# A change to a kernel

A Trainium2 kernel in raw Bass. Each change is traced through the code before it is run; then its result is given, and at the end why.

## The inputs

From the reference program:

~~~python
D_MODEL = 1024
BATCH = 1
SEQ = 512
DEPTH = 1
DEC_BATCH = 8
DEC_SEQ = 1
PAST_LEN = 4096
PAGE_SIZE = 128
PLE_DIM = 256
N_HEADS = 16
QK_NOPE = 64
QK_ROPE = 32
V_HEAD = 64
Q_LORA = 384
KV_LORA = 256
ROPE_THETA = 10000.0
ATTN_SCALE = (QK_NOPE + QK_ROPE) ** -0.5
Q_BLOCK = 128
C_CONV = 512
CONV_WIDTH = 31
CONV_STATE = CONV_WIDTH - 1
N_GROUPS = 4
EXPERTS_PER_GROUP = 8
N_EXPERTS = N_GROUPS * EXPERTS_PER_GROUP
TOP_K = 2
D_EXPERT = 256
MOE_BLOCK = 128
DN_ALPHA = (2 * DEPTH) ** 0.25
DN_BETA = (8 * DEPTH) ** -0.25
LN_EPS = 1e-5
RMS_EPS = 1e-6
NEG_INF = -1e30
OFF_KV = Q_LORA
OFF_KR = OFF_KV + KV_LORA
OFF_CONV = OFF_KR + QK_ROPE
OFF_GA = OFF_CONV + 2 * C_CONV
OFF_GB = OFF_GA + D_MODEL
D_IN = OFF_GB + D_MODEL
IN_OFFSETS = (OFF_KV, OFF_KR, OFF_CONV, OFF_GA, OFF_GB)
kernel_name = "hybrid_conv_mla_hiermoe_deepnorm_step"
~~~

The reference program's inputs, by name, type and shape:

~~~text
x_prompt: float32 [1, 512, 1024]
x_sample: float32 [8, 1, 1024]
cache_ckv: float32 [1, 320, 128, 256]
cache_krope: float32 [1, 320, 128, 32]
state_conv: float32 [1, 8, 30, 512]
page_table: int32 [8, 32]
p_prompt: float32 [1, 1, 512, 256]
p_sample: float32 [1, 8, 1, 256]
w_in: float32 [1, 1024, 3744]
q_norm_g: float32 [1, 384]
w_uq: float32 [1, 384, 1536]
kv_norm_g: float32 [1, 256]
w_uk: float32 [1, 256, 16, 64]
w_uv: float32 [1, 256, 16, 64]
w_o_attn: float32 [1, 1024, 1024]
w_dw: float32 [1, 31, 512]
b_dw: float32 [1, 512]
conv_ln_g: float32 [1, 512]
conv_ln_b: float32 [1, 512]
w_pw2: float32 [1, 512, 1024]
w_out: float32 [1, 1024, 1024]
ln1_g: float32 [1, 1024]
ln1_b: float32 [1, 1024]
w_group: float32 [1, 1024, 4]
w_router: float32 [1, 1024, 32]
w_gate: float32 [1, 32, 1024, 256]
w_up: float32 [1, 32, 1024, 256]
w_down: float32 [1, 32, 256, 1024]
ln2_g: float32 [1, 1024]
ln2_b: float32 [1, 1024]
w_ple_gate: float32 [1, 1024, 1024]
w_ple_proj: float32 [1, 256, 1024]
ple_norm_g: float32 [1, 1024]
~~~

## The kernel

This version passes the check below. Parts that the changes do not touch are left out, as marked.

~~~python
from contextlib import ExitStack
import numpy as np
import concourse.bass as bass
from concourse import mybir
F32 = mybir.dt.float32
I32 = mybir.dt.int32
U32 = mybir.dt.uint32
ALU = mybir.AluOpType
ACT = mybir.ActivationFunctionType
AX = mybir.AxisListType
P = 128
D = 1024
NPR = 512
NS = 8
T = NPR + NS
TH = T // 2
# ... lines 17 to 22 stand in the diff
KC = CC // P
CW = 31
NA = KKV + 1 + KQ + 2 * KC
B_CKV, B_KR, B_CQ, B_CA, B_CB = 0, KKV, KKV + 1, KKV + 1 + KQ, KKV + 1 + KQ + KC
PAIRW = 2 * KQ * P + 2 * KKV * P + 2 * KVL
PAGE, NPAGES = 128, 32
NPOOL = 5 * NS * NPAGES // 4
NEXP, NGRP, EPG, DE = 32, 4, 8, 256
CAP = 64
EPAIRS = NEXP // 2
OVB = 2 * T // CAP
SLOTS = (NEXP + OVB) * CAP
# ... lines 35 to 41 stand in the diff
H_X2, H_PLE, H_STEPS, HA_STEPS = 10, 11, 14, 6
SCALE = float((NOPE + ROPE) ** -0.5)
ALPHA = float(2.0 ** 0.25)
LN_EPS, RMS_EPS = 1e-5, 1e-6
# ... lines 46 to 63 left out
A_HT = 12480
# ... lines 65 to 71 left out
A_KT = A_QT + 4 * T
# ... lines 73 to 75 left out
A_KRING = A_PT + 2 * 2048
# ... lines 77 to 81 left out
A_ERING = A_PAIR
# ... lines 83 to 85 left out
A_PC = A_WUV + 2048
A_PTS = A_PC + 512
# ... lines 88 to 98 left out
A_XG = A_MIX
# ... lines 100 to 109 left out
A_F = A_W0
ARENA = max(A_END1, A_W0 + 2 * EW)
def decoder_layer(nc, a, o):
    ctx = ExitStack()
    with ctx:
        def sb(name, shape, dt=F32):
            return ctx.enter_context(nc.sbuf_tensor(name, shape, dt))
        def sem(name):
            return ctx.enter_context(nc.semaphore(name))
        arena = sb("arena", [P, ARENA])
        ps = ctx.enter_context(nc.psum_tensor("ps", [P, 8, 512], F32))
# ... lines 121 to 124 left out
        pages = sb("pages", [1, NS * NPAGES], I32)
        eps = sb("eps", [P, 2])
        ident, ones, utri, maskw = con[:, CI:CI + P], con[:, C1:C1 + P], con[:, CU:CU + P], con[:, CM:CM + 512]
        xT = at(A_XT, KD * T).rearrange("p (k t) -> p k t", k=KD)
        hT = at(A_HT, NA * T).rearrange("p (b t) -> p b t", b=NA)
# ... lines 130 to 140 left out
        def take(n):
            small[0] += n
            return at(small[0] - n, n)
# ... lines 144 to 151 left out
        kT = at(A_KT, 4 * NPR).rearrange("p (s x t) -> p s x t", s=2, x=2)
        vv = at(A_V, 2 * NPR).rearrange("p (s j v) -> p s j v", s=2, j=4)
        vf = at(A_V, 2 * NPR).rearrange("p (s n) -> p s n", s=2)
# ... lines 155 to 157 left out
        mx = sb("mx", [P, 2, 4])
        nb = sb("nb", [P, 2, 4])
        rs = sb("rs", [P, 2, 4])
        rr = sb("rr", [P, 2, 4])
        def sqc(c):
            return at(A_S + c * T, T)
        kring = at(A_KRING, 2 * 3072).rearrange("p (s n) -> p s n", s=2)
# ... lines 165 to 174 stand in the diff
        pc = at(A_PC, 512).rearrange("p (s n) -> p s n", s=2)
        pts = at(A_PTS, 512).rearrange("p (s n) -> p s n", s=2)
        olat = at(A_OLAT, 256)
        olT = at(A_OLT, 512).rearrange("p (c r n) -> p c r n", c=KKV, r=2)
        ckvs = take(KVL)[0:NS]
        pnT = take(P)[0:NS]
        assert small[0] <= A_END1
        sm = sb("sm", [P, 8])
        rsum = sb("rsum", [P, 20])
        pnm = sb("pnm", [P, NS])
        er = at(A_ERING, 2 * 20 * P).rearrange("p (s k m) -> p s k m", s=2, k=20)
# ... lines 186 to 208 left out
        ms, ms2, ohs, pos, ef, gx, gg = (by_tile(n) for n in (32, 32, 32, 32, 2, 4, 4))
# ... lines 210 to 216 left out
        slotu = sb("slotu", [P, 2, TILES], U32)
# ... lines 218 to 220 left out
        tokrow = at(A_X1T + 512, P)[0:SLOTS // P]
        idx = sb("idx", [P, SLOTS // P], U32)
        idc = sb("idc", [P, 2], U32)
        wx = [at(A_W0, 2 * EW).rearrange("p (x n) -> p x n", x=2), at(A_W1, 2 * EW).rearrange("p (x n) -> p x n", x=2)]
        xg = at(A_XG, 2 * D).rearrange("p (s n) -> p s n", s=2)
# ... lines 226 to 232 left out
        fb = at(A_F, 10 * D).rearrange("p (s n) -> p s n", s=10)
        fbT = at(A_F + 9 * D, D).rearrange("p (k n) -> p k n", k=KD)
        zrow = at(A_MIX, P)[0:SLOTS // P]
        x1d = nc.dram_tensor("x1_scratch", (T, D), F32, kind="Internal").ap()
        ybd = nc.dram_tensor("y_scratch", (SLOTS, D), F32, kind="Internal").ap()
        tokd = nc.dram_tensor("token_of_slot", (SLOTS, 1), F32, kind="Internal").ap()
        s_con = sem("s_con")
# ... lines 240 to 254 left out
        s_kf = sem("s_kf")
# ... lines 256 to 267 left out
        s_ta = sem("s_ta")
        s_td = sem("s_td")
        s_o = sem("s_o")
        s_ot = sem("s_ot")
# ... lines 272 to 277 stand in the diff
        s_sqc = sem("s_sqc")
        s_d = sem("s_d")
        s_da = sem("s_da")
        s_dd = sem("s_dd")
        s_sk = sem("s_sk")
        s_ske = sem("s_ske")
        s_rnd = sem("s_rnd")
        s_pcx = sem("s_pcx")
        s_pt = sem("s_pt")
        s_pte = sem("s_pte")
        s_ov = sem("s_ov")
# ... lines 289 to 308 left out
        s_tl = sem("s_tl")
# ... lines 310 to 318 left out
        s_own = sem("s_own")
        class Moe:
            def __init__(self, n):
                self.ic = sem(n + "ic")
                self.xg = [sem(n + "xga"), sem(n + "xgb")]
# ... lines 324 to 331 left out
                self.y = sem(n + "y")
                self.ya = sem(n + "ya")
                self.yd = sem(n + "yd")
                self.yw = [sem(n + "ywa"), sem(n + "ywb")]
# ... lines 336 to 341 stand in the diff
            sp.dma_start(con[:], a["con"]).then_inc(s_con, 16)
            sp.dma_start(xT[:, 0:4], a["xT"][:, 0:4]).then_inc(s_x, 16)
            sp.dma_start(w1[:, 0], a["w1"][0]).then_inc(s_w1[0], 16)
            sp.dma_start(xT[:, 4:8], a["xT"][:, 4:8]).then_inc(s_x, 16)
            sp.dma_start(w1[:, 1], a["w1"][1]).then_inc(s_w1[1], 16)
            sp.dma_start(rq, a["rope"][0]).then_inc(s_con, 16)
            sp.dma_start(rc, a["rope"][1]).then_inc(s_con, 16)
            sp.dma_start(rsn, a["rope"][2]).then_inc(s_con, 16)
            sp.dma_start(vec[:], a["vec"]).then_inc(s_con, 16)
            sp.dma_start(pages[:], a["pages"]).then_inc(s_con, 16)
            sp.dma_start(exs[:], a["state"]).then_inc(s_con, 16)
# ... lines 353 to 360 left out
            sp.dma_start(tokd.rearrange("(q p) o -> q (p o)", p=P), zrow[:]).then_inc(s_z, 16)
            with sp.Fori(1, PAIRS // 2) as i:
                for s in range(2):
                    sp.wait_ge(s_g, 4 * (2 * i + s - 1))
                    sp.dma_start(pw[:, s], a["wpair"][bass.ds(2 * i + s, 1)].rearrange("a p n -> (a p) n")
                                 ).then_inc(s_pw[s], 16)
            sp.wait_ge(s_nrm, N_NRM)
            sp.dma_start(o["ckv"], hT[:, B_CKV:B_CKV + KKV, :]).then_inc(s_out, 16)
            sp.dma_start(o["krope"], hT[64:96, B_KR, :]).then_inc(s_out, 16)
# ... lines 370 to 394 stand in the diff
            sp.wait_ge(s_z, 16)
            sp.dma_start(wuv[:], a["wuv"]).then_inc(s_wuv, 16)
# ... lines 397 to 406 stand in the diff
                    sp.sem_inc(s_own, 1)
                    v_pages(r, g, g)
# ... lines 409 to 414 stand in the diff
            for s in range(2):
                sp.dma_start(wo[:, s], a["wo"][s]).then_inc(s_wo[s], 16)
            sp.wait_ge(s_out, 64)
            sp.dma_start(wbig[:], a["w_out"]).then_inc(s_wb, 16)
            sp.dma_start(rw[:], a["w_rt"]).then_inc(s_wb, 16)
            with sp.Fori(1, KD // 2) as i:
                for s in range(2):
                    sp.wait_ge(s_b, 2 * i + s - 1)
                    sp.dma_start(wo[:, s], a["wo"][bass.ds(2 * i + s, 1)].rearrange("a p k m -> (a p) k m")
                                 ).then_inc(s_wo[s], 16)
            sp.wait_ge(s_mt, KD)
            sp.dma_start(x1[:, 0:4], a["x"][0:NPR].rearrange("(t p) n -> p t n", p=P)).then_inc(s_wb, 16)
            sp.dma_start(x1[0:NS, 4], a["x"][NPR:T]).then_inc(s_wb, 16)
            sp.dma_start(lnr[:], a["lnrows"][:, 0:2]).then_inc(s_wb, 16)
# ... lines 429 to 432 left out
            for t in range(TILES):
                sp.wait_ge(s_fd, FD * (t + 1))
                sp.dma_start(x1d[t * P:t * P + ROWS[t]], x1[0:ROWS[t], t]).then_inc(s_x1, 16)
# ... lines 436 to 438 left out
            sp.dma_start(ln2r[:], a["lnrows"][:, 2:4]).then_inc(s_plw, 16)
            sp.wait_ge(s_r, R_STEPS)
            sp.dma_start(pgr[:], a["lnrows"][:, 4]).then_inc(s_plw, 16)
# ... lines 442 to 450 left out
            with sp.If(flag > 0):
                with sp.Fori(0, OVB // 2) as i:
                    sp.wait_ge(s_ovr, i + 1)
                    sp.sem_inc(s_own, 1)
# ... lines 455 to 460 left out
            for t in range(TILES):
                sp.wait_ge(s_hd, H_STEPS * (t + 1))
                sp.dma_start(o["y"][t * P:t * P + ROWS[t]], fb[0:ROWS[t], 6 + t % 2]).then_inc(s_yo[t % 2], 16)
# ... lines 464 to 467 left out
        def _(pe):
            mm = nc.tensor.matmul
            tr = nc.tensor.transpose
# ... lines 471 to 485 left out
            pe.wait_ge(s_con, 112)
# ... lines 487 to 498 left out
            def gen_q(p, s, x, n):
                if x == 0:
                    pe.wait_ge(s_pw[s], 16 * n)
                    if isinstance(p, int) and p == 0:
                        pe.wait_ge(s_nrm, N_NRM)
# ... lines 504 to 534 left out
            def scores(p, s, x):
                hh = 2 * p + x
                if x == 0:
                    pe.wait_ge(s_gd, 6 * p + 5)
                    pe.wait_ge(s_ga, 4 * p + 4)
                    if isinstance(p, int) and p == 0:
                        pe.wait_ge(s_kf, 4)
# ... lines 542 to 567 left out
            def values(p, s):
# ... lines 569 to 574 left out
                y.then_inc(s_o, 1)
# ... lines 576 to 599 left out
            pe.wait_ge(s_gd, 6 * PAIRS)
# ... lines 601 to 617 left out
            pe.wait_ge(s_ln, LN_STEPS)
            pe.wait_ge(s_sqc, 2 * KC + 1)
            def unit(r, jj, u):
                s, slot = jj % 2, u % 2
                if u == 0:
                    pe.wait_ge(s_er[s], 32 * r + 16 * (jj // 2 + 1))
                    pe.wait_ge(s_da, 1 + 8 * r + 2 * jj)
                elif u == 1:
# ... lines 626 to 628 left out
                w0, n = ((0, KD), (KD, KC), (KD + KC, KD))[u]
                for k in range(n):
                    for h in range(2):
                        mov = aT[:, k] if u == 1 else xT[:, k]
                        y = mm(ps[:, 2 * slot + h, 0:TH], er[:, s, w0 + k], mov[:, h * TH:(h + 1) * TH],
                               start=(k == 0), stop=(k == n - 1))
                y.then_inc(s_d, 1)
# ... lines 636 to 664 stand in the diff
                pe.wait_ge(s_on, 1 + r)
                pe.sem_inc(s_own, 1)
                for bb in range(4):
# ... lines 668 to 682 stand in the diff
                        y = mm(ps[32 * bb:32 * bb + 32, 7, 0:KVL], pts[:, s, u * P + 32 * bb:u * P + 32 * bb + 32],
                               kk[:, bb, u], start=False, stop=(g == 15 and u == 1))
                y.then_inc(s_ov, 1)
            def o_turn(r):
                pe.wait_ge(s_on, 1 + r + 1)
                for c in range(KKV):
                    y = tr(ps[:, 6, c * P:(c + 1) * P], olat[:, c * P:(c + 1) * P], ident)
                y.then_inc(s_pt, 1)
            def round_(r):
                for half in range(2):
                    for q in range(6):
                        unit(r, 2 * half + q // 3, q % 3)
                        lo, hi = (16 * q) // 6, (16 * (q + 1)) // 6
                        for g in range(lo, hi):
                            if half == 0:
                                k_step(r, g)
# ... lines 699 to 704 stand in the diff
                o_turn(r)
            pe.sem_inc(s_d, 4)
            pe.sem_inc(s_ov, 2)
            with pe.Fori(0, 2) as r:
                round_(r)
            pe.wait_ge(s_wuv, 16)
            pe.wait_ge(s_pte, 1 + 36)
            for hd in range(HEADS):
                x = hd % 2
                for c in range(KKV):
                    y = mm(ps[64 * x:64 * x + 64, 4, (hd // 2) * NS:(hd // 2 + 1) * NS],
# ... lines 716 to 720 left out
            pe.wait_ge(s_ot, PAIRS)
# ... lines 722 to 738 left out
            def turn_x1(t):
                n = ROWS[t]
                pe.wait_ge(s_fd, FD * (t + 1))
# ... lines 742 to 753 left out
            pe.wait_ge(s_mt, KD)
            for t in range(TILES):
                n, s = ROWS[t], t % 2
                if t >= 2:
                    pe.wait_ge(s_fd, FD * (t - 2) + 1)
# ... lines 759 to 770 left out
            mm(ps[:, 7, 256:288], ones, pf[:, TILES], start=True, stop=True).then_inc(s_rp, 1)
            pe.wait_ge(s_tl, 16)
            tr(ps[:, 6, 0:SLOTS // P], tokrow[:, :], ident[0:SLOTS // P, 0:SLOTS // P]).then_inc(s_rp, 1)
            def experts(m, p, n, w, xslot, wwait, credit=0):
                pe.wait_ge(m.xg[xslot], 16 * n)
# ... lines 776 to 845 left out
        def _(act):
# ... lines 847 to 856 left out
            av(tmp[64:128, 0], hT[0:64, B_KR], ACT.Copy).then_inc(s_kro, 1)
            act.wait_ge(s_ini, N_INI)
            act.wait_ge(s_ss, 1)
            av(tmph[:, 1], ps[:, 4:6, 0:TH], ACT.Sqrt, bias=eps[:, 0:1], scale=1.0 / KVL).then_inc(s_rt, 1)
            act.wait_ge(s_ss, 2)
            av(tmph[:, 2], ps[:, 6:8, 0:TH], ACT.Sqrt, bias=eps[:, 0:1], scale=1.0 / QL).then_inc(s_rt, 1)
            for c in range(KC):
                av(hT[:, B_CB + c], hT[:, B_CB + c], ACT.Sigmoid).then_inc(s_u, 1)
# ... lines 865 to 867 left out
            def out_k(p, s):
                act.wait_ge(s_g, 4 * p + 2)
                for x in range(2):
                    av(kT[0:64, s, x], ps[64 * x:64 * x + 64, 0, :], ACT.Copy).then_inc(s_ga, 1)
# ... lines 872 to 879 left out
            def out_p(p, x):
                hh = 2 * p + x
                if not (isinstance(p, int) and p == 0):
                    act.wait_ge(s_o, p)
# ... lines 884 to 887 left out
            def pair(p, s, last=False):
# ... lines 889 to 898 left out
                act.wait_ge(s_o, p + 1)
# ... lines 900 to 910 left out
            pair(PAIRS - 2, 0)
            pair(PAIRS - 1, 1, last=True)
# ... lines 913 to 917 left out
            for c in range(KC):
                act.wait_ge(s_ln, 7 + c)
                av(aT[:, c], aT[:, c], ACT.Silu, bias=vec[:, VLB + c:VLB + c + 1],
# ... lines 921 to 926 stand in the diff
                    act.wait_ge(s_dd, 1 + 4 * r + jj)
                    av(sgh, ps[:, 0:2, 0:TH], ACT.Sigmoid).then_inc(s_da, 1)
# ... lines 929 to 946 stand in the diff
                                    act.wait_ge(s_pt, 18 * r + g)
                                av(pc[:, g % 2], S[:, g * 256:(g + 1) * 256], ACT.Exp, bias=sm[:, 1:2], scale=SCALE,
                                   accum_out=rsum[:, g:g + 1]).then_inc(s_pcx, 1)
                    if half == 0:
                        act.wait_ge(s_sk, 17 * r + 17)
                        av(S[:, 4096:4097], ps[:, 4, 0:1], ACT.Copy).then_inc(s_ske, 1)
            act.wait_ge(s_os, 1)
            av(oT[:, :, NPR:T], ps[:, 4, 0:PAIRS * NS].rearrange("p (k b) -> p k b", k=PAIRS), ACT.Copy).then_inc(s_ose, 1)
# ... lines 955 to 962 left out
            for t in range(TILES):
                act.wait_ge(s_fd, FD * t + 4)
# ... lines 965 to 969 left out
            av(gg[:], gx[:], ACT.Exp).then_inc(s_ra, 1)
            act.wait_ge(s_r, R_EXP2)
            av(gf, gf, ACT.Exp).then_inc(s_ra, 1)
            def experts(m, p, xs, n, c=0):
# ... lines 974 to 978 left out
                if not (isinstance(n, int) and n == 0):
                    act.wait_ge(m.yw[xs], 16 * n)
                av(yb[:, xs, 0:512], ps[:, 6, :], ACT.Copy).then_inc(m.ya, 1)
# ... lines 982 to 984 left out
                rows = ybd[q * P:(q + 1) * P] if isinstance(q, int) else ybd[bass.ds(q * P, P)]
                act.dma_start(rows, yb[:, xs]).then_inc(m.yw[xs], 16)
# ... lines 987 to 993 left out
            with act.If(flag > 0):
                act.wait_ge(moe.yw[0], 16 * EPAIRS // 2)
                act.sem_inc(ovm.xa, 1)
                act.sem_inc(ovm.ya, 1)
                act.sem_inc(s_ovr, 1)
                with act.Fori(0, OVB // 2) as i:
                    experts(ovm, i, 0, 0, c=1)
                    act.wait_ge(ovm.yw[0], 16 * i + 16)
                    act.sem_inc(s_ovr, 1)
            with act.Else():
                act.wait_ge(moe.y, EPAIRS)
            for t in range(TILES):
# ... lines 1006 to 1013 left out
                av(fb[0:n, 5], ps[0:n, 0:2, :].rearrange("p h n -> p (h n)"), ACT.Sigmoid).then_inc(s_hsc, 1)
                act.wait_ge(s_hd, H_STEPS * t + H_PLE)
                av(fb[0:n, 8], fb[0:n, 5], ACT.Square, accum_out=rstd[0:n, 0:1]).then_inc(s_hsc, 1)
                act.wait_ge(s_hsc, HA_STEPS * t + 5)
                av(rstd[0:n, 1:2], rstd[0:n, 0:1], ACT.Sqrt, bias=eps[0:n, 0:1], scale=1.0 / D).then_inc(s_hsc, 1)
        @block.vector
        def _(dve):
# ... lines 1021 to 1025 left out
            v.memset(qlat, 0.0).then_inc(s_ini, 1)
            v.memset(qrs, 0.0).then_inc(s_ini, 1)
            dve.wait_ge(s_ht, KKV)
            h = hT[:, B_CKV:B_CKV + KKV]
            v.tensor_tensor(sq[:, 0:KKV], h, h, ALU.mult).then_inc(s_sq, 1)
            dve.wait_ge(s_ht, B_CQ + KQ)
            h = hT[:, B_CQ:B_CQ + KQ]
            v.tensor_tensor(sq[:, KKV:KKV + KQ], h, h, ALU.mult).then_inc(s_sq, 1)
            dve.wait_ge(s_con, 112)
            dve.wait_ge(s_kro, 1)
            kr = hT[64:128, B_KR]
            v.tensor_tensor(tmp[64:128, 0], tmp[64:128, 0], rsn[64:128], ALU.mult).then_inc(s_nrm, 1)
            v.tensor_tensor(kr, kr, rc[64:128], ALU.mult).then_inc(s_nrm, 1)
            dve.wait_ge(s_nrm, 2)
            v.tensor_tensor(kr, kr, tmp[64:128, 0], ALU.add).then_inc(s_nrm, 1)
# ... lines 1041 to 1061 left out
            def conv_s():
                e3 = exw.rearrange("p (b w) -> p b w", b=NS)
                for c in range(KC):
# ... lines 1065 to 1068 left out
                    v.tensor_reduce(aT[:, c, NPR:T], e3, AX.X, ALU.add).then_inc(s_sc, 1)
# ... lines 1070 to 1072 left out
            def out_q(p, s, x):
# ... lines 1074 to 1079 left out
                v.tensor_copy(dst, qT[64:128, s, x, NPR:T]).then_inc(s_gd, 1)
# ... lines 1081 to 1083 left out
            def out_lat(p):
                dve.wait_ge(s_g, 4 * p + 4)
                for x in range(2):
                    sl = slice(2 * p + x, 2 * p + x + 1) if isinstance(p, int) else bass.ds(2 * p + x, 1)
# ... lines 1088 to 1090 left out
            def masks(p, x):
# ... lines 1092 to 1094 left out
                for n, i in enumerate((0, 2, 1, 3)):
                    dve.wait_ge(s_s, 3 * hh + (1, 1, 2, 3)[n])
                    dve.sem_inc(s_own, 1)
# ... lines 1098 to 1109 left out
            def out_p(p, x):
                hh = 2 * p + x
                if not (isinstance(p, int) and p == 0):
                    dve.wait_ge(s_o, p)
# ... lines 1114 to 1167 left out
            v.tensor_copy(qrs[:, :, 0:HEADS], ps[0:32, 0, 0:P].rearrange("p (b h) -> p b h", b=NS)).then_inc(s_qc, 1)
            v.tensor_copy(ckvs, ps[0:NS, 1, 0:KVL]).then_inc(s_qc, 1)
            v.tensor_copy(krs[:], hT[64:96, B_KR, NPR:T]).then_inc(s_qc, 1)
# ... lines 1171 to 1180 left out
            dve.sem_inc(s_dd, 1)
            dve.sem_inc(s_on, 1)
            dve.sem_inc(s_pte, 1)
            dve.wait_ge(s_qc, 3)
            def gated(r, jj):
                dve.wait_ge(s_d, 4 + 12 * r + 3 * jj + 2)
                dve.wait_ge(s_da, 1 + 8 * r + 2 * jj + 1)
# ... lines 1188 to 1202 stand in the diff
                dve.wait_ge(s_pt, 18 * r + 1)
                v.tensor_copy(pnT, ps[0:NS, 6, 0:P]).then_inc(s_pte, 1)
                for g in range(16):
# ... lines 1206 to 1218 stand in the diff
                v.tensor_copy(olT[:, :, bass.ds(r, 1)].rearrange("p c a n -> p c (a n)"),
                              ps[:, 6, 0:256].rearrange("p (c n) -> p c n", c=KKV)).then_inc(s_pte, 1)
            def b_block(j, s):
                dve.wait_ge(s_b, j + 1)
                sl = slice(j, j + 1) if isinstance(j, int) else bass.ds(j, 1)
                if not (isinstance(j, int) and j == 0):
                    dve.wait_ge(s_mt, j)
                v.tensor_tensor(sgh, ps[:, 2 * s:2 * s + 2, 0:TH],
                                sigBh[:, sl].rearrange("p a h t -> p (a h) t"), ALU.mult).then_inc(s_bt, 1)
                dve.wait_ge(s_bt, j + 1)
                m = mixT[:, sl].rearrange("p a t -> p (a t)")
# ... lines 1230 to 1260 left out
            for t in range(TILES):
# ... lines 1262 to 1267 left out
                dve.wait_ge(s_fd, FD * t + 1)
# ... lines 1269 to 1345 left out
            def experts(m, p, xs, n, c=0):
# ... lines 1347 to 1353 left out
                if not (isinstance(n, int) and n == 0):
                    dve.wait_ge(m.yw[xs], 16 * n)
                v.tensor_copy(yb[:, xs, 512:1024], ps[:, 7, :]).then_inc(m.yd, 1)
# ... lines 1357 to 1362 left out
            with dve.If(flag > 0):
                dve.wait_ge(moe.yw[0], 16 * EPAIRS // 2)
                dve.sem_inc(ovm.xd, 1)
                dve.sem_inc(ovm.yd, 1)
# ... lines 1367 to 1371 left out
            for t in range(TILES):
                n, b = ROWS[t], H_STEPS * t
                dve.wait_ge(s_gt[t % 2][0], 16 * (t // 2 + 1))
                v.tensor_scalar(fb[0:n, t % 2], fb[0:n, t % 2], gates[0:n, 0, t:t + 1], None, ALU.mult).then_inc(s_hd, 1)
                dve.wait_ge(s_hd, b + 1)
                dve.wait_ge(s_gt[t % 2][1], 16 * (t // 2 + 1))
                v.scalar_tensor_tensor(out=fb[0:n, 8], in0=fb[0:n, 2 + t % 2], scalar=gates[0:n, 1, t:t + 1],
                                       in1=fb[0:n, t % 2], op0=ALU.mult, op1=ALU.add).then_inc(s_hd, 1)
# ... lines 1380 to 1386 left out
                v.tensor_tensor(fb[0:n, 5], fb[0:n, 5], ps[0:n, 2:4, :].rearrange("p h n -> p (h n)"),
# ... lines 1388 to 1393 left out
                y = fb[0:n, 6 + t % 2]
                v.scalar_tensor_tensor(out=y, in0=fb[0:n, 5], scalar=rstd[0:n, 1:2], in1=pgr[0:n], op0=ALU.mult,
                                       op1=ALU.mult).then_inc(s_hd, 1)
                dve.wait_ge(s_hd, b + 13)
# ... lines 1398 to 1424 stand in the diff
                q = p if c == 0 else EPAIRS + p
# ... lines 1426 to 1435 stand in the diff
            with pool.Fori(1, EPAIRS // 2) as i:
                for s in range(2):
                    gather(moe, 2 * i + s, s)
            pool.wait_ge(moe.xt, EPAIRS)
            flag = pool.value_load(ovi[0:1, 16:17], min_val=0, max_val=OVB)
            with pool.If(flag > 0):
                pool.sem_inc(ovm.xt, 1)
                with pool.Fori(0, OVB // 2) as i:
# ... lines 1444 to 1447 left out
            pool.wait_ge(moe.yw[0], 16 * EPAIRS // 2)
            pool.wait_ge(moe.yw[1], 16 * EPAIRS // 2)
            for t in range(TILES):
                n = ROWS[t]
# ... lines 1452 to 1458 stand in the diff
    con = np.zeros((P, NCON), np.float32)
    q = np.arange(P)
    con[:, CI:CI + P] = np.eye(P)
    con[:, C1:C1 + P] = 1.0
    con[:, CU:CU + P] = q[:, None] < q[None, :]
    con[:, CM + 384:CM + 512] = np.where(q[None, :] <= q[:, None], 0.0, NEG)
    con[:, CTHR:CTHR + 8] = CAP * np.arange(1, 9)
    con[:, CGID:CGID + 32] = np.arange(32) // EPG
    con[:, CEID:CEID + 32] = np.arange(32)
    con[:, CEB:CEB + 32] = CAP * np.arange(32)
# ... lines 1469 to 1476 left out
    half = ROPE // 2
# ... lines 1478 to 1489 left out
def laid_out(i):
# ... lines 1491 to 1494 left out
    kr = w_in[:, o_kr:o_kr + ROPE]
    krs = np.concatenate([kr[:, 16:], kr[:, :16]], 1)
# ... lines 1497 to 1506 left out
    ukt = np.zeros((PAIRS, P, 2, KVL), np.float32)
    ukt[:, :NOPE] = uk.transpose(2, 1, 0).reshape(NOPE, PAIRS, 2, KVL).transpose(1, 0, 2, 3)
    wpair = np.concatenate([uq, by_pair(uk), by_pair(uv), ukt.reshape(PAIRS, P, -1)], -1)
    gates = np.concatenate([blocks(w_in[:, o_ga:o_ga + D]), blocks(i["w_pw2"][0]), blocks(w_in[:, o_ga + D:])], 2)
    vec = np.concatenate([np.asarray(v).reshape(-1, P).T for v in
                          (i["q_norm_g"][0], i["kv_norm_g"][0], i["b_dw"][0], i["conv_ln_g"][0], i["conv_ln_b"][0])]
                         + [i["w_dw"][0].T.reshape(KC, P, CW).transpose(1, 0, 2).reshape(P, KC * CW)], 1)
    state = np.zeros((P, KC, NS, CW), np.float32)
    state[..., :CW - 1] = i["state_conv"][0].transpose(2, 0, 1).reshape(KC, P, NS, CW - 1).transpose(1, 0, 2, 3)
    ex = np.concatenate([i["w_gate"][0], i["w_up"][0]], -1).reshape(NEXP, KD, P, 2 * DE).transpose(0, 2, 1, 3)
    dn = i["w_down"][0].reshape(NEXP, 2, P, D).transpose(0, 2, 1, 3)
# ... lines 1518 to 1534 stand in the diff
def kernel(**inputs):
    import concourse.bacc as bacc
    from concourse.bass_utils import run_bass_kernel_spmd
    arrays = laid_out({n: np.asarray(v) for n, v in inputs.items()})
# ... lines 1539 to 1544 left out
    y, ckv, kr, cp, cs = (r[f"out_{n}"] for n in ("y", "ckv", "krope", "conv_p", "conv_s"))
    ckv = ckv.transpose(2, 1, 0).reshape(T, KVL)
    kr = kr.T
# ... lines 1548 to 1552 left out
~~~

## The check

Each version is built for the chip and then run in the instruction-level simulator with its race detector on. The run must end, and the outputs must be finite and agree with the reference within bounds. A version can fail by a data race, a semaphore race, a deadlock, NaN or inf, wrong values, a read of memory that it has not written, or a refusal by the build. The simulator fills memory that was never written with NaN and refuses most reads of bytes that still belong to an earlier tile.

## Change 1, to the kernel above

~~~diff
--- before.py
+++ after.py
@@ -17,6 +17,7 @@
 KD = D // P
 QL, KVL, ROPE, NOPE, VH = 384, 256, 32, 64, 64
 KQ, KKV = QL // P, KVL // P
+KR = (KVL + ROPE) // 3
 HEADS = 16
 PAIRS = HEADS // 2
 CC = 512
@@ -35,7 +36,7 @@
 EW = KD * 2 * DE + 2 * D
 TILES = 5
 ROWS = [P, P, P, P, NS]
-N_NRM, LN_STEPS, RND, FD = 10, 10, 9, 8
+N_NRM, LN_STEPS, RND, FD = 10, 10, 13, 8
 CONV_STEPS = KC * CW
 N_INI = 6
 R_EXP, R_EXP2, R_RANK, R_SLOT, R_STEPS = 12, 19, 29, 51, 57
@@ -165,10 +166,8 @@
         qlat = take(KKV * NS * 32).rearrange("p (c b h) -> p c b h", c=KKV, b=NS)
         qrr = take(NS * HEADS).rearrange("p (b h) -> p b h", b=NS)
         qrs = take(NS * 32).rearrange("p (b h) -> p b h", b=NS)[0:32]
-        qcur = take(KKV * 4 * 32).rearrange("p (c b h) -> p c b h", c=KKV, b=4)
-        qrcur = take(4 * 32).rearrange("p (b h) -> p b h", b=4)[0:32]
-        knew = sb("knew", [P, KKV, 4])
-        krnew = sb("krnew", [32, 4])
+        qcur = take(3 * 4 * 32).rearrange("p (c b h) -> p c b h", c=3, b=4)[0:KR]
+        knew = sb("knew", [KR, 3, 4])
         krs = sb("krs", [32, NS])
         S = at(A_S, 4104)
         wuv = at(A_WUV, 2048).rearrange("p (c n) -> p c n", c=KKV)
@@ -272,6 +271,7 @@
         s_qs = sem("s_qs")
         s_qc = sem("s_qc")
         s_k = [sem("s_ka"), sem("s_kb")]
+        s_kp = [sem("s_kpa"), sem("s_kpb")]
         s_wuv = sem("s_wuv")
         s_er = [sem("s_era"), sem("s_erb")]
         s_cm = sem("s_cm")
@@ -336,6 +336,10 @@
         moe, ovm = Moe("m_"), Moe("o_")
         s_ovw = sem("s_ovw")
         s_ovr = sem("s_ovr")
+        def kpage(s, j):
+            return kring[0:KR, s, j * 3 * P:(j + 1) * 3 * P]
+        def vpage(s, j):
+            return kring[:, s, j * KVL:(j + 1) * KVL]
         block = ctx.enter_context(nc.Block())
         @block.sync
         def _(sp):
@@ -370,25 +374,17 @@
             sp.wait_ge(s_gl, 2 * KC)
             sp.dma_start(o["conv_p"], ext[:, :, NPR:NPR + CW - 1]).then_inc(s_out, 16)
             sp.dma_start(o["conv_s"], exs[:]).then_inc(s_out, 16)
-            def page(r, bb, n):
-                return sp.value_load(pages[0:1, bass.ds(4 * NPAGES * r + bb * NPAGES + n, 1)], min_val=0, max_val=NPOOL - 1)
+            numbers = [sp.alloc_register(f"sp_page{j}") for j in range(4)]
             def k_pages(r, g, s):
-                kk = kring[:, s, 0:2048].rearrange("p (b u n) -> p b u n", b=4, u=2)
-                kr = kring[0:32, s, 2048:3072].rearrange("p (b u n) -> p b u n", b=4, u=2)
-                for bb in range(4):
-                    for u in range(2):
-                        pg = page(r, bb, 2 * g + u)
-                        sp.dma_start(kk[:, bb, u, :], a["kcT"][bass.ds(pg, 1)].rearrange("a p n -> (a p) n")
-                                     ).then_inc(s_k[s], 16)
-                        sp.dma_start(kr[:, bb, u, :], a["krT"][bass.ds(pg, 1)].rearrange("a p n -> (a p) n")
-                                     ).then_inc(s_k[s], 16)
+                sp.load(numbers, pages[0:1, bass.ds(8 * (16 * r + g), 4)])
+                for j in range(4):
+                    pg = sp.snap(numbers[j], min_val=0, max_val=NPOOL - 1)
+                    sp.dma_start(kpage(s, j), a["kT"][bass.ds(pg, 1)].rearrange("a p n -> (a p) n")).then_inc(s_k[s], 16)
             def v_pages(r, g, s):
-                kk = kring[:, s, 0:2048].rearrange("p (b u n) -> p b u n", b=4, u=2)
-                for bb in range(4):
-                    for u in range(2):
-                        pg = page(r, bb, 2 * g + u)
-                        sp.dma_start(kk[:, bb, u, :], a["vc"][bass.ds(pg, 1)].rearrange("a p n -> (a p) n")
-                                     ).then_inc(s_k[s], 16)
+                sp.load(numbers, pages[0:1, bass.ds(8 * (16 * r + g), 4)])
+                for j in range(4):
+                    pg = sp.snap(numbers[j], min_val=0, max_val=NPOOL - 1)
+                    sp.dma_start(vpage(s, j), a["vc"][bass.ds(pg, 1)].rearrange("a p n -> (a p) n")).then_inc(s_k[s], 16)
             sp.wait_ge(s_con, 112)
             sp.wait_ge(s_ha, NA)
             sp.wait_ge(s_o, PAIRS)
@@ -397,10 +393,12 @@
             with sp.Fori(0, 2) as r:
                 for g in range(2):
                     sp.wait_ge(s_ov, 2 + 17 * r - 1 + g)
+                    sp.sem_inc(s_own, 1)
                     k_pages(r, g, g)
                 with sp.Fori(1, 8) as gg:
                     for s in range(2):
                         sp.wait_ge(s_sk, 17 * r + 2 * gg + s - 1)
+                        sp.sem_inc(s_own, 1)
                         k_pages(r, 2 * gg + s, s)
                 for g in range(2):
                     sp.wait_ge(s_sk, 17 * r + 15 + g)
@@ -409,6 +407,7 @@
                 with sp.Fori(1, 8) as gg:
                     for s in range(2):
                         sp.wait_ge(s_ov, 2 + 17 * r + 2 * gg + s)
+                        sp.sem_inc(s_own, 1)
                         v_pages(r, 2 * gg + s, s)
             sp.wait_ge(s_d, 4 + 24)
             sp.wait_ge(s_os, 1)
@@ -636,29 +635,25 @@
             def k_step(r, g):
                 s = g % 2
                 if g == 0:
-                    pe.wait_ge(s_rnd, RND * r + 4)
+                    pe.wait_ge(s_rnd, RND * r + 8)
                 pe.wait_ge(s_ske, 1 + 17 * r + max(g - 1, 0))
-                pe.wait_ge(s_k[s], 3072 * r + 256 * (g // 2 + 1))
-                kk = kring[:, s, 0:2048].rearrange("p (b u c n) -> p b u c n", b=4, u=2, c=2)
-                kr = kring[0:32, s, 2048:3072].rearrange("p (b n) -> p b n", b=4)
-                for c in range(KKV):
+                pe.wait_ge(s_k[s], 1024 * r + 64 * (g // 2 + 1))
+                pe.wait_ge(s_kp[s], 1024 * r + 64 * (g // 2 + 1))
+                kk = kring[0:KR, s].rearrange("p (b u c n) -> p b u c n", b=4, u=2, c=3)
+                for c in range(3):
                     for bb in range(4):
-                        mm(ps[32 * bb:32 * bb + 32, 4 + s, 0:256], qcur[:, c, bb], kk[:, bb, :, c, :],
-                           start=(c == 0), stop=False)
-                for bb in range(4):
-                    y = mm(ps[32 * bb:32 * bb + 32, 4 + s, 0:256], qrcur[:, bb], kr[:, bb],
-                           start=False, stop=True)
+                        y = mm(ps[32 * bb:32 * bb + 32, 4 + s, 0:256], qcur[:, c, bb], kk[:, bb, :, c, :],
+                               start=(c == 0), stop=(c == 2))
                 y.then_inc(s_sk, 1)
             def k_new(r):
                 pe.wait_ge(s_ske, 1 + 17 * r + 15)
                 for bb in range(4):
-                    for c in range(KKV):
-                        mm(ps[32 * bb:32 * bb + 32, 4, 0:1], qcur[:, c, bb], knew[:, c, bb:bb + 1],
-                           start=(c == 0), stop=False)
-                    y = mm(ps[32 * bb:32 * bb + 32, 4, 0:1], qrcur[:, bb], krnew[:, bb:bb + 1], start=False, stop=True)
+                    for c in range(3):
+                        y = mm(ps[32 * bb:32 * bb + 32, 4, 0:1], qcur[:, c, bb], knew[:, c, bb:bb + 1],
+                               start=(c == 0), stop=(c == 2))
                 y.then_inc(s_sk, 1)
             def v_new(r):
-                pe.wait_ge(s_rnd, RND * r + 7)
+                pe.wait_ge(s_rnd, RND * r + 11)
                 pe.wait_ge(s_pte, 1 + 18 * r)
                 tr(ps[0:NS, 6, 0:P], pnm[:, :], ident).then_inc(s_pt, 1)
                 pe.wait_ge(s_pte, 1 + 18 * r + 1)
@@ -668,15 +663,23 @@
                     y = mm(ps[32 * bb:32 * bb + 32, 7, 0:KVL], pnT[:, 32 * bb:32 * bb + 32], ckvs[:, :],
                            start=True, stop=False)
                 y.then_inc(s_ov, 1)
+            def v_turn(r, g):
+                s = g % 2
+                pe.wait_ge(s_pcx, 17 * r + g + 2)
+                if g == 0:
+                    pe.wait_ge(s_ske, 1 + 17 * r + 17)
+                elif g >= 2:
+                    pe.wait_ge(s_pte, 1 + 18 * r + g)
+                for u in range(2):
+                    y = tr(ps[:, 4 + s, u * P:(u + 1) * P], pc[:, s, u * P:(u + 1) * P], ident)
+                y.then_inc(s_pt, 1)
             def v_step(r, g):
                 s = g % 2
-                pe.wait_ge(s_pcx, 17 * r + g + 2)
-                pe.wait_ge(s_pte, 1 + 18 * r + g + 1)
-                for u in range(2):
-                    y = tr(ps[:, 6, u * P:(u + 1) * P], pc[:, s, u * P:(u + 1) * P], ident)
-                y.then_inc(s_pt, 1)
+                if g < 15:
+                    v_turn(r, g + 1)
                 pe.wait_ge(s_pte, 1 + 18 * r + g + 2)
-                pe.wait_ge(s_k[s], 3072 * r + 2048 + 128 * (g // 2 + 1))
+                pe.wait_ge(s_k[s], 1024 * r + 512 + 64 * (g // 2 + 1))
+                pe.wait_ge(s_kp[s], 1024 * r + 512 + 64 * (g // 2 + 1))
                 kk = kring[:, s, 0:2048].rearrange("p (b u n) -> p b u n", b=4, u=2)
                 for u in range(2):
                     for bb in range(4):
@@ -699,6 +702,7 @@
                             else:
                                 if g == 0:
                                     v_new(r)
+                                    v_turn(r, 0)
                                 v_step(r, g)
                     if half == 0:
                         k_new(r)
@@ -921,6 +925,9 @@
                    scale=vec[:, VLG + c:VLG + c + 1]).then_inc(s_sqc, 1)
             act.sem_inc(s_da, 1)
             act.sem_inc(s_ske, 1)
+            act.wait_ge(s_o, PAIRS)
+            for s in range(2):
+                act.dma_start(er[:, s], a["wgate"][s]).then_inc(s_er[s], 16)
             def gate(r, jj, u):
                 act.wait_ge(s_d, 4 + 12 * r + 3 * jj + u + 1)
                 if u == 0:
@@ -929,18 +936,31 @@
                 else:
                     av(sigBh[:, bass.ds(4 * r + jj, 1)].rearrange("p a h t -> p (a h) t"), ps[:, 0:2, 0:TH],
                        ACT.Sigmoid).then_inc(s_da, 1)
+            def next_block(s, j):
+                act.dma_start(er[:, s], a["wgate"][j].rearrange("a p k m -> (a p) k m")
+                              ).then_inc(s_er[s], 16)
             with act.Fori(0, 2) as r:
                 for half in range(2):
                     for q in range(6):
                         if q % 3 != 1:
                             gate(r, 2 * half + q // 3, q % 3)
-                        for g in range((16 * q) // 6, (16 * (q + 1)) // 6):
+                        if q % 3 == 2:
+                            s = q // 3
+                            if half == 0:
+                                next_block(s, bass.ds(4 * r + 2 + s, 1))
+                            else:
+                                with act.If(r < 1):
+                                    next_block(s, slice(4 + s, 5 + s))
+                        lo, hi = (16 * q) // 6, (16 * (q + 1)) // 6
+                        if half == 1:
+                            lo, hi = (lo + 1 if q else 0), min(hi + 1, 16)
+                        for g in range(lo, hi):
                             if half == 0:
                                 act.wait_ge(s_sk, 17 * r + g + 1)
                                 av(S[:, g * 256:(g + 1) * 256], ps[:, 4 + g % 2, 0:256], ACT.Copy).then_inc(s_ske, 1)
                             else:
                                 if g == 0:
-                                    act.wait_ge(s_rnd, RND * r + 6)
+                                    act.wait_ge(s_rnd, RND * r + 10)
                                     av(rsum[:, 16:17], S[:, 4096:4097], ACT.Exp, bias=sm[:, 1:2],
                                        scale=SCALE).then_inc(s_pcx, 1)
                                 if g >= 2:
@@ -1188,15 +1208,20 @@
                 v.tensor_tensor(mixh[:, bass.ds(4 * r + jj, 1)].rearrange("p a h t -> p (a h) t"),
                                 ps[:, 2:4, 0:TH], sgh, ALU.mult).then_inc(s_dd, 1)
             with dve.Fori(0, 2) as r:
-                v.tensor_copy(qcur, qlat[:, :, bass.ds(4 * r, 4), :]).then_inc(s_rnd, 1)
-                v.tensor_copy(qrcur, qrs[:, bass.ds(4 * r, 4), :]).then_inc(s_rnd, 1)
-                v.tensor_copy(knew[:], hT[:, B_CKV:B_CKV + KKV, bass.ds(NPR + 4 * r, 4)]).then_inc(s_rnd, 1)
-                v.tensor_copy(krnew[:], krs[:, bass.ds(4 * r, 4)]).then_inc(s_rnd, 1)
+                now, new = bass.ds(4 * r, 4), bass.ds(NPR + 4 * r, 4)
+                ckv = hT[:, B_CKV:B_CKV + KKV]
+                v.tensor_copy(qcur[:, 0:2], qlat[0:KR, :, now, :]).then_inc(s_rnd, 1)
+                v.tensor_copy(qcur[0:32, 2], qrs[:, now, :]).then_inc(s_rnd, 1)
+                v.tensor_copy(knew[:, 0:2], ckv[0:KR, :, new]).then_inc(s_rnd, 1)
+                v.tensor_copy(knew[0:32, 2], krs[:, now]).then_inc(s_rnd, 1)
+                for c in range(KKV):
+                    v.tensor_copy(qcur[32 + 32 * c:64 + 32 * c, 2], qlat[KR:P, c, now, :]).then_inc(s_rnd, 1)
+                    v.tensor_copy(knew[32 + 32 * c:64 + 32 * c, 2], ckv[KR:P, c, new]).then_inc(s_rnd, 1)
                 gated(r, 0)
                 gated(r, 1)
                 dve.wait_ge(s_ske, 1 + 17 * r + 17)
                 v.tensor_reduce(sm[:, 0:1], S[:, 0:4097], AX.X, ALU.max).then_inc(s_rnd, 1)
-                dve.wait_ge(s_rnd, RND * r + 5)
+                dve.wait_ge(s_rnd, RND * r + 9)
                 v.tensor_scalar(sm[:, 1:2], sm[:, 0:1], -SCALE, None, ALU.mult).then_inc(s_rnd, 1)
                 dve.wait_ge(s_pcx, 17 * r + 1)
                 v.tensor_scalar(pnm[:], con[:, bass.ds(CM8 + NS * r, NS)], rsum[:, 16:17], None, ALU.mult).then_inc(s_rnd, 1)
@@ -1206,13 +1231,13 @@
                     if g in (2, 10):
                         gated(r, 2 + (g == 10))
                     dve.wait_ge(s_pt, 18 * r + g + 2)
-                    dve.wait_ge(s_ov, 2 + 17 * r + max(g - 1, 0))
-                    v.tensor_copy(pts[:, g % 2], ps[:, 6, 0:256]).then_inc(s_pte, 1)
+                    dve.wait_ge(s_ov, 2 + 17 * r + (g if g >= 2 else 0))
+                    v.tensor_copy(pts[:, g % 2], ps[:, 4 + g % 2, 0:256]).then_inc(s_pte, 1)
                 dve.wait_ge(s_pcx, 17 * r + 17)
                 v.tensor_reduce(sm[:, 3:4], rsum[:, 0:17], AX.X, ALU.add).then_inc(s_rnd, 1)
-                dve.wait_ge(s_rnd, RND * r + 8)
+                dve.wait_ge(s_rnd, RND * r + 12)
                 v.reciprocal(sm[:, 4:5], sm[:, 3:4]).then_inc(s_rnd, 1)
-                dve.wait_ge(s_rnd, RND * r + 9)
+                dve.wait_ge(s_rnd, RND * r + 13)
                 dve.wait_ge(s_ov, 2 + 17 * r + 17)
                 v.tensor_scalar(olat, ps[:, 7, 0:KVL], sm[:, 4:5], None, ALU.mult).then_inc(s_on, 1)
                 dve.wait_ge(s_pt, 18 * r + 18)
@@ -1398,27 +1423,55 @@
                 v.tensor_tensor(y, y, x, ALU.add).then_inc(s_hd, 1)
         @block.gpsimd
         def _(pool):
-            g = nc.gpsimd
+            gp = nc.gpsimd
             pool.wait_ge(s_nrm, 3)
             for s in range(2):
                 for x in range(2):
-                    g.tensor_copy(kT[64:128, s, x], hT[64:128, B_KR, 0:NPR]).then_inc(s_kf, 1)
+                    gp.tensor_copy(kT[64:128, s, x], hT[64:128, B_KR, 0:NPR]).then_inc(s_kf, 1)
+            numbers = [pool.alloc_register(f"pool_page{j}") for j in range(4)]
+            def k_pages(r, g, s):
+                pool.load(numbers, pages[0:1, bass.ds(8 * (16 * r + g) + 4, 4)])
+                for j in range(4):
+                    pg = pool.snap(numbers[j], min_val=0, max_val=NPOOL - 1)
+                    pool.dma_start(kpage(s, 4 + j), a["kT"][bass.ds(pg, 1)].rearrange("a p n -> (a p) n")
+                                   ).then_inc(s_kp[s], 16)
+            def v_pages(r, g, s):
+                pool.load(numbers, pages[0:1, bass.ds(8 * (16 * r + g) + 4, 4)])
+                for j in range(4):
+                    pg = pool.snap(numbers[j], min_val=0, max_val=NPOOL - 1)
+                    pool.dma_start(vpage(s, 4 + j), a["vc"][bass.ds(pg, 1)].rearrange("a p n -> (a p) n")
+                                   ).then_inc(s_kp[s], 16)
+            pool.wait_ge(s_con, 112)
             pool.wait_ge(s_o, PAIRS)
-            with pool.Fori(0, KD // 2) as i:
-                for s in range(2):
-                    pool.wait_ge(s_d, 4 + 3 * (2 * i + s) - 3)
-                    g.dma_start(er[:, s], a["wgate"][bass.ds(2 * i + s, 1)].rearrange("a p k m -> (a p) k m")
-                                ).then_inc(s_er[s], 16)
+            with pool.Fori(0, 2) as r:
+                for g in range(2):
+                    pool.wait_ge(s_ov, 2 + 17 * r - 1 + g)
+                    pool.sem_inc(s_own, 1)
+                    k_pages(r, g, g)
+                with pool.Fori(1, 8) as gg:
+                    for s in range(2):
+                        pool.wait_ge(s_sk, 17 * r + 2 * gg + s - 1)
+                        pool.sem_inc(s_own, 1)
+                        k_pages(r, 2 * gg + s, s)
+                for g in range(2):
+                    pool.wait_ge(s_sk, 17 * r + 15 + g)
+                    pool.sem_inc(s_own, 1)
+                    v_pages(r, g, g)
+                with pool.Fori(1, 8) as gg:
+                    for s in range(2):
+                        pool.wait_ge(s_ov, 2 + 17 * r + 2 * gg + s)
+                        pool.sem_inc(s_own, 1)
+                        v_pages(r, 2 * gg + s, s)
             pool.wait_ge(s_z, 16)
             pool.wait_ge(s_r, R_SLOT)
             for t in range(TILES):
                 n = ROWS[t]
                 for k in range(2):
-                    g.indirect_dma_start(tokd, bass.IndirectOffsetOnAxis(ap=slotu[0:n, k, t:t + 1], axis=0),
+                    gp.indirect_dma_start(tokd, bass.IndirectOffsetOnAxis(ap=slotu[0:n, k, t:t + 1], axis=0),
                                          con[0:n, CTOK + t:CTOK + t + 1], None).then_inc(s_tk, 16)
             pool.wait_ge(s_tk, 32 * TILES)
             pool.wait_ge(s_r, R_SLOT + 2)
-            g.dma_start(tokrow, tokd.rearrange("(q p) o -> q (p o)", p=P)).then_inc(s_tl, 16)
+            gp.dma_start(tokrow, tokd.rearrange("(q p) o -> q (p o)", p=P)).then_inc(s_tl, 16)
             pool.wait_ge(s_r, R_STEPS)
             pool.wait_ge(s_x1, 16 * TILES)
             def gather(m, p, xs, c=0):
@@ -1426,10 +1479,10 @@
                 sl = slice(q, q + 1) if isinstance(q, int) else bass.ds(q, 1)
                 if c or not (isinstance(p, int) and p < 2):
                     pool.wait_ge(m.xt, p - 1 if c == 0 else p + 1)
-                g.tensor_copy(idc[:, xs:xs + 1], idx[:, sl]).then_inc(m.ic, 1)
+                gp.tensor_copy(idc[:, xs:xs + 1], idx[:, sl]).then_inc(m.ic, 1)
                 pool.wait_ge(m.ic, p + 1)
                 pool.sem_inc(s_own, 1)
-                g.indirect_dma_start(xg[:, xs], None, x1d, bass.IndirectOffsetOnAxis(ap=idc[:, xs:xs + 1], axis=0)
+                gp.indirect_dma_start(xg[:, xs], None, x1d, bass.IndirectOffsetOnAxis(ap=idc[:, xs:xs + 1], axis=0)
                                      ).then_inc(m.xg[xs], 16)
             for s in range(2):
                 gather(moe, s, s)
@@ -1452,7 +1505,7 @@
                 if t >= 2:
                     pool.wait_ge(s_hd, H_STEPS * (t - 2) + 2)
                 for k in range(2):
-                    g.indirect_dma_start(fb[0:n, 2 * k + t % 2], None, ybd,
+                    gp.indirect_dma_start(fb[0:n, 2 * k + t % 2], None, ybd,
                                          bass.IndirectOffsetOnAxis(ap=slotu[0:n, k, t:t + 1], axis=0)
                                          ).then_inc(s_gt[t % 2][k], 16)
 def constants():
@@ -1518,17 +1571,18 @@
     con, rope = constants()
     rows = np.stack([i[n][0] for n in ("ln1_g", "ln1_b", "ln2_g", "ln2_b", "ple_norm_g")])
     ple = np.concatenate([i["p_prompt"][0].reshape(NPR, -1), i["p_sample"][0].reshape(NS, -1)])
-    ckv = i["cache_ckv"][0]
+    ckv, ckr = i["cache_ckv"][0], i["cache_krope"][0]
+    kT = np.concatenate([ckv[..., :KR], ckv[..., P:P + KR], ckr, ckv[..., KR:P], ckv[..., P + KR:]], 2).transpose(0, 2, 1)
+    steps = i["page_table"].reshape(2, 4, NPAGES // 2, 2).transpose(0, 2, 1, 3)
     out = {
         "xT": chunks(x.T), "x": x, "w1": blocks(first), "wpair": wpair, "wgate": gates, "wo": blocks(i["w_o_attn"][0]),
         "wuv": chunks(uv.reshape(KVL, -1)), "w_out": chunks(i["w_out"][0]),
         "w_rt": chunks(np.concatenate([i["w_group"][0], i["w_router"][0]], 1)),
         "wexp": np.concatenate([ex.reshape(NEXP, P, -1), dn.reshape(NEXP, P, -1)], -1),
         "w_plg": chunks(i["w_ple_gate"][0]), "w_plp": chunks(i["w_ple_proj"][0]), "plT": chunks(ple.T),
-        "kcT": ckv.transpose(0, 2, 1).reshape(NPOOL, KKV, P, PAGE).transpose(0, 2, 1, 3).reshape(NPOOL, P, -1),
-        "krT": i["cache_krope"][0].transpose(0, 2, 1), "vc": ckv,
+        "kT": kT.reshape(NPOOL, 3, KR, PAGE).transpose(0, 2, 1, 3).reshape(NPOOL, KR, 3 * PAGE), "vc": ckv,
         "state": state, "vec": vec, "con": con, "rope": rope,
-        "lnrows": np.broadcast_to(rows[None], (P, 5, D)), "pages": i["page_table"].reshape(1, -1),
+        "lnrows": np.broadcast_to(rows[None], (P, 5, D)), "pages": steps.reshape(1, -1),
     }
     return {n: np.ascontiguousarray(v) for n, v in out.items()}
 OUTS = {"y": (T, D), "ckv": (P, KKV, T), "krope": (ROPE, T), "conv_p": (P, KC, CW - 1), "conv_s": (P, KC, NS, CW)}
~~~

### Trace

1. The hunks in order.
 - `KR = (256+32)//3 = 96`; `RND` goes from 9 to 13.
 - `qcur` becomes [96,3,4,32] and `knew` [96,3,4]; `qrcur` and `krnew` go.
 - New semaphores `s_kp[0..1]`; new helpers `kpage` and `vpage`.
 - SP loads pages j=0..3 of a step, Pool loads j=4..7, and `pages` is reordered.
 - PE: `k_step` and `k_new` use three 96-row chunks; `v_turn` writes banks 4/5 instead of 6, one step ahead.
 - ACT takes over the `er` loads, and its exp loop runs one step ahead.
 - DVE: eight copies at the start of a round; `pts` is read from banks 4/5.
 - Pool: `g` is renamed `gp`, and a page loop replaces the `wgate` loop.
 - Host: `kT` and the page order.

2. Does the chunk order agree between host and chip? The host concatenates ckv[0:96], ckv[128:224], rope, ckv[96:128], ckv[224:256], giving 288 rows as 3×96. On chip, `qcur[:, 0:2]` takes `qlat[0:KR]` for c=0,1, that is features 0..95 and 128..223. Chunk 2 has `qrs` at rows 0..31, `qlat[96:128, 0]` at 32..63 and `qlat[96:128, 1]` at 64..95. `knew` is built the same way. All 96 rows of all three chunks are written, so no stationary row is left as NaN. The space is `take(3*4*32)` = 384 words, against 256+128 before.

3. Is each new operand legal? The DVE copies have one input and start at partitions 0, 32, 64 or 96, with 32 or 96 rows; element counts agree on both sides, [32,4,32] and [32,4]. The matmuls contract over 96 rows from partition 0, with 32 output rows at 32*bb and a moving operand of [96,2,128], so 256 columns, half a bank. `start=(c == 0)` clears the bits per bank and quadrant, and each bb has its own quadrant.

4. Pages. `steps` is indexed (r, g, bb, u), so entry 8*(16r+g)+2bb+u. SP reads offset 0..3 (bb 0,1) and Pool 4..7 (bb 2,3). `kpage(s,j)` covers words 384j..384j+383; j=7 ends at 3072, the slot size. The view `(b u c n)` with c=3 puts page 2b+u at 384(2b+u). `vpage` is 256 wide, 2048 in all, matching `(b u n)`.

5. Counts of `s_k` and `s_kp`. Each visit adds 4*16 = 64 to each. A slot gets 8 K visits and 8 V visits a round: 512+512 = 1024. PE waits `1024 * r + 64 * (g // 2 + 1)` for K and 1024r+512+64(...) for V. At r=0, g=0: 64; g=7: 256; g=15, V: 1024; r=1, g=0: 1088. All are full totals of issued transfers. The Trainium skill warns that transfers in flight sharing a semaphore can meet an intermediate count; here nothing beyond the awaited total is in flight, since the next visit to a slot follows PE's use of it.

6. Is the slot free before a refill? K page g waits `s_sk` 17r+g-1, reached when `k_step` g-2 ends: g=2 needs 1, g=15 needs 14. V pages 0 and 1 wait 17r+15 and 17r+16, that is `k_step` 14 and 15. Pool's V words 1024..2047 overlap SP's K words 1024..1535. Could these meet unordered? PE waited for both `s_k` and `s_kp` before the `s_sk` increment, so the SP write has landed. V page g waits 2+17r+g, which is `v_step` g-2 complete. For r=1, K waits 18 and 19, `v_step` 14 and 15. The orders hold.

7. Pool's first use: it waits `s_con` 112 before reading `pages`, and `s_ov` ≥ 1 before writing `kring`, which PE gives only after its earlier work. SP's waits on `s_ha` and `s_z` are absent on Pool ahead of its page loop. `zrow` sits at `A_MIX`; `mixh` is written by `gated` while `kring` is live, so the two regions do not appear to share bytes. The arena offsets are left out.

8. `s_rnd`: copies 1..8, max 9, scale 10, `pnm` 11, sum 12, reciprocal 13. The waits are PE 13r+8, DVE 13r+9, ACT 13r+10, PE `v_new` 13r+11, DVE +12 and +13. All agree with `RND` = 13. Round 1 rewrites `qcur` after DVE has waited for `o_turn`, which PE issues after every `k_step` and `k_new`.

9. Banks 4/5. `v_turn(r,0)` waits `s_ske` 1+17r+17, so ACT's read of column 4096 in bank 4 and of step 15 in bank 5 are over; `v_turn(r,1)` follows on PE. For g≥2 it waits `s_pte` 1+18r+g. `pnT` gives 1+18r+1 and `pts` copy g' gives 1+18r+g'+2, so copy g-2 is done. DVE reads bank 4+g%2 while PE may write 4+(g+1)%2: different banks. Round 1's `k_step` 0 follows `v_step` 15, which waited for copy 15. The later use of bank 4 waits 1+36. No collision.

10. `pts` reuse: DVE waits `s_ov` 2+17r+g for g≥2, `v_step` g-2. `s_pt` is 1+16+1 = 18 a round, and copy g waits 18r+g+2, which is `v_new` plus turns 0..g. `pc` reuse: ACT waits `s_pt` 18r+g, turn g-2.

11. Does looking ahead deadlock? `v_step` 1 calls `v_turn` 2, needing `s_pcx` 17r+4, exp 2. ACT's ranges are 0-2, 3-5, 6-8, 9-10, 11-13, 14-15; PE's steps are 0-1, 2-4, 5-7, 8-9, 10-12, 13-15. Before unit q=2, PE needs exp 5, issued by ACT in q=1 before the gate that waits for that unit. Before unit q=5 it needs exp 13, issued in q=4. DVE's `gated` at g=2 waits for unit q=1; PE before it needs copies 0 and 1 only. At g=10, PE needs copies through 9. No cycle.

12. `er` on ACT. Blocks 0,1 come first, then r=0 loads 2,3,4,5 and r=1 loads 6,7. Slot 0 reaches 16, 32, 48, 64, matching 32r+16(jj//2+1). Each `next_block` follows `gate(..., 2)`, which waits for the third unit of that jj, the last reader. The old first load also waited `s_d` ≥ 1. Does that removal expose bytes? `er` is 5120 words at `A_PAIR`, wider than the 3584 of the pair ring. ACT reaches the load after `s_ln` 7+c waits and `s_o` 8, so the pair phase on PE and DVE is behind it. What lies in the extra words is left out.

13. `gp` replaces each printed `g.` in the Pool block, so loop variable `g` hides nothing. Loading four registers with `load` and then `snap` per page takes a value at each visit; the Trainium skill does not say whether a list is taken.

14. Weighing: no printed line leads to a failure. The riskiest new access is the transpose into banks 4/5, closed by `pe.wait_ge(s_ske, 1 + 17 * r + 17)` and `pe.wait_ge(s_pte, 1 + 18 * r + g)`. The remainder is the earlier `er` load over unseen offsets and the register load form. The forecast is a pass.

Verdict before the run: it passes the check (chance of passing: 82 in 100).

### Result

The version passed the check.

## Why change 1 passed

A near version deadlocked:

~~~text
DeadlockException: Deadlock detected!
simulate(): machine quiescent with 5 timeline(s) still parked — deadlock:
  Core 0: ACT waits for PE, PE waits for ACT.
  The program has branches, so an instruction said to be still to come may never run.
  Core 0: ACT is stuck at I-6766 (FusedRegOps, just before kernel.py:937): s_d (Sem146) is 12 and must be >= 13. PE I-1441 (Matmult, kernel.py:632) adds 1 on each pass of its loop, and PE is stuck in that loop at I-1965; 11 more instructions would add to it.
[cut]
~~~

From that version to this one:

~~~diff
--- before.py
+++ after.py
@@ -952,5 +952,8 @@
                                 with act.If(r < 1):
                                     next_block(s, slice(4 + s, 5 + s))
-                        for g in range((16 * q) // 6, (16 * (q + 1)) // 6):
+                        lo, hi = (16 * q) // 6, (16 * (q + 1)) // 6
+                        if half == 1:
+                            lo, hi = (lo + 1 if q else 0), min(hi + 1, 16)
+                        for g in range(lo, hi):
                             if half == 0:
                                 act.wait_ge(s_sk, 17 * r + g + 1)
~~~

The place that could break most easily is the order of gates and exponentials on ACT. In `v_step`, PE now issues `v_turn(r, g + 1)` before the products of step g, and that turn waits `pe.wait_ge(s_pcx, 17 * r + g + 2)` with its own g. Each step before 15 therefore needs one exponential more than its own number.

PE runs steps 0-1 and 2-4 before unit q=2. Step 4 issues turn 5, which at r=0 needs `s_pcx` ≥ 7: the increment for column 16 and exponentials 0..5.

The near version gave ACT the same ranges as PE, so ACT had issued only 0..4 (`s_pcx` 6) when it reached `gate(r, 2, 2)`. That gate waits `s_d` ≥ 4+6+2+1 = 13. The message shows `s_d` at 12, four credits plus eight units, and names ACT and PE as waiting for each other. PE's own wait is cut off; it is likely turn 5.

`lo, hi = (lo + 1 if q else 0), min(hi + 1, 16)` moves the ranges to 0-2, 3-5, 6-8, 9-10, 11-13, 14-15. Exponential 5 now precedes the gate, and 8 precedes the gate at q=3. The deciding rule is in the code: ACT reaches its waits in program order, so what PE needs before a unit must stand ahead of that unit's gate.

The trace in hindsight. The forecast was right. Step 11 decided it: it lists the ACT and PE ranges and ties exponential 5 to the gate before unit q=2, the very point where the near version stopped. It checks the units q=2 and q=5 and leaves out q=3, which needs exponential 8 and has it in 6-8.

The totals of 64 and 1024, the thirteen `s_rnd` steps, the 18 of `s_pt` and the 5120 against 3584 words recount correctly.

Steps 7 and 12 rested in part on arena offsets that are left out, and step 13 left the list form of `load` open. The pass settles these for the simulator; the chip was not run.

To carry over. When one engine's loop is moved a step ahead inside units that another engine gates, list for each gate the highest item the first engine needs before that unit, and check that the gating engine issues it before the gate's wait.
